# A change to a kernel

A Trainium2 kernel in raw Bass. Each change is traced through the code before it is run; then its result is given, and at the end why.

## The inputs

From the reference program:

~~~python
D_MODEL = 1024
BATCH = 1
SEQ = 1024
DEPTH = 4
DEC_BATCH = 8
DEC_SEQ = 1
PAST_LEN = 1024
PAGE_SIZE = 128
N_MIXERS = 3
N_LAYERS_A = (DEPTH + 2) // 3
N_LAYERS_B = (DEPTH + 1) // 3
N_LAYERS_C = DEPTH // 3
NORM_EPS = 1e-6
LN_EPS = 1e-5
A_EXPAND = 2
D_A = A_EXPAND * D_MODEL
CHUNK = 128
A_GROUPS = 4
HEAD_DIM = 64
N_HEADS = D_MODEL // HEAD_DIM
N_KV_HEADS = N_HEADS // 8
Q_PER_KV = N_HEADS // N_KV_HEADS
WINDOW = 128
ROPE_THETA = 10000.0
D_RNN = D_MODEL
C_BLOCKS = 4
C_BLOCK_W = D_RNN // C_BLOCKS
CONV_W = 4
LRU_C = 8.0
kernel_name = 'hybrid_gmlp_swa_rglru_decode_step'
~~~

The reference program's inputs, by name, type and shape:

~~~text
x_prompt: float32 [1, 1024, 1024]
x_sample: float32 [8, 1, 1024]
cache_b_k: float32 [1, 8, 128, 2, 64]
cache_b_v: float32 [1, 8, 128, 2, 64]
state_c_conv: float32 [1, 8, 3, 1024]
state_c_h: float32 [1, 8, 1024]
norm_pre: float32 [4, 1024]
norm_post: float32 [4, 1024]
a_w_in: float32 [2, 1024, 6144]
a_ln_g: float32 [2, 2048]
a_ln_b: float32 [2, 2048]
a_w_s: float32 [2, 4, 128, 128]
a_b_s: float32 [2, 4, 128]
a_w_out: float32 [2, 2048, 1024]
b_w_in: float32 [1, 1024, 2304]
b_sinks: float32 [1, 16]
b_w_out: float32 [1, 1024, 1024]
c_w_in: float32 [1, 1024, 2048]
c_conv_w: float32 [1, 4, 1024]
c_conv_b: float32 [1, 1024]
c_w_a: float32 [1, 4, 256, 256]
c_b_a: float32 [1, 1024]
c_w_x: float32 [1, 4, 256, 256]
c_b_x: float32 [1, 1024]
c_lam: float32 [1, 1024]
c_w_out: float32 [1, 1024, 1024]
~~~

## The kernel

This version passes the check below. Parts that the changes do not touch are left out, as marked.

~~~python
from contextlib import ExitStack
import numpy as np
import concourse.bass as bass
from concourse import mybir
F32 = mybir.dt.float32
F32R = mybir.dt.float32r
ALU = mybir.AluOpType
ACT = mybir.ActivationFunctionType
AX = mybir.AxisListType
P = 128
D = 1024
KT = D // P
# ... lines 13 to 15 left out
CH = 3
CW = NT // CH
# ... lines 18 to 21 left out
WIN = 128
# ... lines 23 to 25 left out
W_RING = 3
SCALE = HD ** -0.5
A_EARLY = 3
LAST = KT - 3
TRIPLE = ((0, 0), (1, 0), (2, 0), (0, 1), (0, 2), (1, 1), (2, 1), (1, 2), (2, 2))
SQ_RING = 15
X_PARTS = (4, 2, 2)
A_PLAIN = 6
A_PAIRS = (3 * MA - A_PLAIN) // 2
# ... lines 35 to 38 left out
N_OPS = 7
# ... lines 40 to 43 left out
        self.result = 0
        self.plain = 0
    def take(self, units, results, plain):
        at = self.unit, self.result, self.plain
# ... lines 48 to 53 left out
        self.sem, self.base = sem, base
    def at(self, n):
        return self.sem, n + self.base
# ... lines 57 to 75 left out
def build(nc, io):
    with ExitStack() as ctx:
# ... lines 78 to 80 left out
        W_AT = base
# ... lines 82 to 85 left out
        def at(name, offset, shape, dtype=F32):
            size = 4
            for n in shape[1:]:
                size *= n
            assert offset + size <= END, (name, offset + size - END)
            return nc.alloc_sbuf_tensor_at(name, shape, dtype, offset=offset)
# ... lines 92 to 99 left out
        w_hi = at("w_hi", W_AT, [P, W_RING, 8, P], F32R)
        w_raw = at("w_raw", W_AT + W_RING * 4096, [P, W_RING, 8, P])
        w_lo = at("w_lo", W_AT + W_RING * 4096, [P, W_RING, 8, P], F32R)
        x = at("x", X_AT, [P, KT, NT])
        rx = keep("rx", [P, NT])
        sq_at = small[0]
        sqt = keep("sqt", [P, NT])
        ssq = keep("ssq", [P, NT])
        vt = at("vt", sq_at, [P, NBLK, P])
        ident = keep("ident", [P, P])
        ones = keep("ones", [P, P])
        decay_t = keep("decay_t", [P, 6, KT])
        g_pre = keep("g_pre", [P, 4, KT])
        g_post = keep("g_post", [P, 4, KT])
# ... lines 114 to 116 left out
        eps = keep("eps", [P, 8])
# ... lines 118 to 122 left out
        sq_own = at("sq_own", a_at + 2592, [P, CW])
        ps = ctx.enter_context(nc.psum_tensor("ps", [P, 8, 512], F32))
        w_loaded = [sem(f"w_loaded{j}") for j in range(W_RING)]
        w_hi_done, w_lo_done = sem("w_hi_done"), sem("w_lo_done")
        w_first, w_first_high, w_first_low = sem("w_first"), sem("w_first_high"), sem("w_first_low")
        result = sem("result")
        evac = [sem("evac0"), sem("evac1")]
# ... lines 130 to 133 left out
        x_own = [sem(f"x_own{c}") for c in range(CH)]
# ... lines 135 to 139 left out
        layers = []
# ... lines 141 to 307 left out
        final = sem("final")
# ... lines 309 to 316 left out
        def part(c):
            return slice(c * CW, (c + 1) * CW)
# ... lines 319 to 325 left out
        for L in layers:
# ... lines 327 to 334 left out
        def ring(u):
            return ordinal[u] % W_RING
        def weighed(u):
            return ordinal[u] + 1
# ... lines 339 to 346 left out
        T_PLACE = {"t1": (0, FIRST), "t3": (0, SECOND), "t2": (HT, SECOND), "t4": (HT, FIRST)}
        def t_raw(name, j):
            k0, cols = T_PLACE[name]
# ... lines 350 to 381 left out
        def triple_done(L, j, c):
            return 3 * (L.r1 - 3) + TRIPLE.index((j, c)) + 1
        def triple_slot(j):
            return (j + 1) % 2
        def squared(L, j, c):
            return L.ysq_done.at(LAST + TRIPLE.index((j, c)) + 1)
        def summed(L, j, c):
# ... lines 389 to 394 stand in the diff
        STEP_PIECES = {0: ((2, 0, KT),), 1: ((3, 0, HALF),), 2: ((3, HALF, KT), (4, 0, KT)),
                       18: ((28, 0, HALF),), 19: ((28, HALF, KT), (29, 0, KT)), 20: ((30, 0, HALF),), 21: ((30, HALF, KT), (31, 0, KT)),
                       22: ((32, 0, HALF),), 23: ((32, HALF, KT),), 24: ((33, 0, KT), (34, 0, HALF)), 25: ((34, HALF, KT),), 26: ((35, 0, KT),)}
        def step_pieces(i):
            if i in STEP_PIECES or i > 18:
                return STEP_PIECES.get(i, ())
            return tuple((p, 0, KT) for p in range(1 + 3 * i // 2, 1 + 3 * (i + 1) // 2))
        def pieces_ended(entries):
            return [p for p, _, end in entries if end == KT]
# ... lines 404 to 416 left out
        def _(sp):
            def weights(u):
                if ordinal[u] >= W_RING:
                    sp.wait_ge(result, results_at_end[ordinal[u] - W_RING])
                sp.dma_start(w_raw[:, ring(u)], io["wu"][u].rearrange("p (k m) -> p k m", m=P)
                             ).then_inc(w_loaded[ring(u)], 16)
            def x_load(c, g):
                ks = slice(g * KT // X_PARTS[c], (g + 1) * KT // X_PARTS[c])
                sp.dma_start(x[:, ks, part(c)], io["xt"].rearrange("k p n -> p k n")[:, ks, part(c)]).then_inc(x_in[c][g], 16)
            for half in range(2):
                ks = slice(4 * half, 4 * half + 4)
# ... lines 428 to 439 left out
            sp.dma_start(g_post[:], io["g_post"]).then_inc(consts, 16)
# ... lines 441 to 462 left out
            def x_back(L, tiles=range(KT)):
# ... lines 464 to 471 left out
            def pairs(L):
# ... lines 473 to 531 left out
                last = N_OPS * (A_PAIRS - 1)
                for first, done in ((0, 3), (4, 3), (8, 5)):
                    sp.wait_ge(*L.prod.at(last + done))
                    for m in range(first, first + 4):
                        y_load(m)
                sp.wait_ge(*L.prod.at(last + 7))
# ... lines 538 to 543 left out
            for L, prev in zip(layers, [None] + layers):
                while u < L.u1:
# ... lines 546 to 554 left out
                    if u == L.u0 + 2 and prev is not None:
                        for c in range(CH):
                            sp.wait_ge(*prev.x_new.at(KT * c + KT))
                            sp.dma_start(io["x_save"].rearrange("k p n -> p k n")[:, :, part(c)], x[:, :, part(c)]
                                         ).then_inc(x_saved, 16)
                    if u == L.u0 + 3 and L.kind != "a":
                        if prev is not None:
                            sp.wait_ge(*L.x_saved.at(16 * CH))
                        sp.wait_ge(*L.h_done.at(CH * KT))
                        sp.wait_ge(*L.sq_done.at(CH * KT))
# ... lines 565 to 576 left out
                    if L.kind == "b" and u == L.u0 + 5:
                        sp.wait_ge(*L.k_rot.at(1))
                        sp.dma_start(io["kp"], L.kf[:, T - WIN:T]).then_inc(L.kout.sem, 16)
                        sp.dma_start(io["ks"][:, WIN - 1, :], L.kf[:, T:NT]).then_inc(L.kout.sem, 16)
                        sp.dma_start(io["ks"][:, 0:WIN - 1, :], io["kct"][:, 1:WIN, :]).then_inc(L.kout.sem, 16)
# ... lines 582 to 586 left out
                    if L.kind == "b" and u == L.u1 - KT + 2:
                        sp.wait_ge(*L.Hh.at(STEPS))
                        sp.wait_ge(*L.y_lo_done.at(1))
                        sp.wait_ge(*L.kout.at(16 * 6))
                        x_back(L)
                    if L.kind == "b" and u == L.u0 + 8:
                        sp.wait_ge(*L.vtok_done.at(2))
# ... lines 594 to 605 stand in the diff
                for i in range(STEPS):
                    p = i % 2
                    pool.wait_ge(*L.X.at(i + 1))
                    if i == 0:
                        nc.gpsimd.memset(L.minus[:], -1.0)
                        nc.gpsimd.drain()
                    nc.gpsimd.tensor_tensor(L.rq[:, p], L.mx[:, p, 2, :], L.mx[:, p, 3, :], ALU.add)
# ... lines 613 to 621 left out
        def _(pe):
# ... lines 623 to 636 left out
            def unit(w, slot, u, r, hi, lo, ready=None, free=None, between=None):
                pe.wait_ge(w_lo_done, weighed(u))
                if r >= 2:
                    pe.wait_ge(evac[slot], 3 * (r // 2))
                mm = product(slot, w, hi, lo, ready, free, between)
                if free is not None:
                    nc.tensor.drain().then_inc(result, 3)
                else:
                    mm.then_inc(result, 3)
            def piece_of(slot, u, ch, hi, lo, halfway=None):
                for k in range(KT):
                    if halfway is not None and k == KT // 2:
                        halfway()
                    for t, (wt, mv) in enumerate(((w_hi, hi), (w_hi, lo), (w_lo, hi))):
                        mm = nc.tensor.matmul(ps[:, 3 * slot + ch, 0:CW], wt[:, ring(u), k, :], mv[:, k, part(ch)],
                                              start=(k == 0 and t == 0), stop=(k == KT - 1 and t == 2))
                return mm
            def unit_by_parts(u, r, hi, lo, spread=None):
                pe.wait_ge(w_lo_done, weighed(u))
                for ch in range(CH):
                    if spread is not None and ch == 1:
                        spread(2)
                    pe.wait_ge(evac[r % 2], 3 * (r // 2) - 2 + ch)
                    piece_of(r % 2, u, ch, hi, lo).then_inc(result, 1)
# ... lines 661 to 666 left out
            def post(L, c):
                if c:
                    pe.wait_ge(*L.yroot.at(c))
                pe.wait_ge(*summed(L, 1, c))
                pe.wait_ge(*squared(L, 2, c))
                nc.tensor.matmul(ps[:, 6, 0:CW], ones[:, :], ssq[:, part(c)], start=True, stop=False)
                nc.tensor.matmul(ps[:, 6, 0:CW], ones[:, :], rx[:, part(c)], start=False, stop=True).then_inc(L.yssq_mm.sem, 1)
            def last_triple(L, hi, lo):
                u, r = L.u1 - 3, L.r1 - 3
                def piece(j, c):
                    slot = triple_slot(j)
# ... lines 678 to 692 stand in the diff
                    for t, (wt, mv) in enumerate(((w_hi, L.h_hi), (w_lo, L.h_hi), (w_hi, L.h_lo))):
                        if t == 2:
                            pe.wait_ge(*L.h_done.at(KT * c + k + 1))
                        mm = nc.tensor.matmul(ps[:, 3 * j + c, 0:CW], wt[:, ring(u + j), k, :], mv[:, k, part(c)],
                                              start=(k == 0 and t == 0), stop=(k == KT - 1 and t == 2))
                    return mm
                def square_sum(k, c):
# ... lines 700 to 702 left out
                    if k == 3:
                        if c == 1 and prev is not None:
                            pe.wait_ge(*prev.yroot.at(CH))
                        if c == 2:
                            pe.wait_ge(*L.root.at(1))
# ... lines 708 to 711 left out
                def spread_sum(c):
                    pe.wait_ge(*L.sq_copy.at(c + 1))
                    nc.tensor.matmul(ps[:, 7 - c % 2, 0:CW], ones[:, :], rx[:, part(c)], start=True, stop=True).then_inc(L.ssq_mm.sem, 1)
                if prev is None:
                    pe.wait_ge(w_first_low, 1)
                else:
                    pe.wait_ge(w_lo_done, weighed(u))
                for c in range(CH):
                    for j in range(2):
                        if r:
                            pe.wait_ge(evac[j], 3 * (r // 2) + (emptied(2, c) - 6 if j == triple_slot(2) else c - 2))
                    if c == 0:
                        for k in range(KT):
                            pe.wait_ge(*L.hi_done.at(k + 1))
                            if prev is None and k == 4:
                                pe.wait_ge(w_lo_done, 1)
                            mm = products(0, k, 0)
                            if k == KT - 1:
                                mm.then_inc(result, 1)
                            square_sum(k, 0)
                        pe.wait_ge(w_lo_done, weighed(u + 1))
                        for k in range(KT):
                            mm = products(1, k, 0)
                        mm.then_inc(result, 1)
# ... lines 736 to 738 left out
                    else:
                        for k in range(KT):
                            pe.wait_ge(*L.hi_done.at(KT * c + k + 1))
                            for j in range(2):
                                mm = products(j, k, c)
                                if k == KT - 1:
                                    mm.then_inc(result, 1)
# ... lines 746 to 750 left out
            def layer_a(L):
# ... lines 752 to 755 left out
                pe.wait_ge(*L.root.at(CH))
# ... lines 757 to 773 left out
                def layer_sums(c):
# ... lines 775 to 779 left out
                    nc.tensor.matmul(ps[:, 7, 0:CW], ones[:, :], ssq[:, part(c)], start=True, stop=True).then_inc(L.stat_mm.sem, 1)
                def tokens(i, ch):
# ... lines 782 to 787 left out
                    ks, cols = {0: (low_k, half), 3: (high_k, half), 5: (low_k, other), 6: (high_k, other)}[i]
                    return L.h_hi[:, ks, cols], L.h_lo[:, ks, cols]
                def bank_free(p, i):
                    turned = p == A_PAIRS - 1
                    if i == 0:
                        pe.wait_ge(*L.comb.at(4 * p - (1 if turned else 3))) if p else pe.wait_ge(evac[0], 3 * ((r + A_PLAIN) // 2))
                    elif i == 1:
                        pe.wait_ge(*L.comb.at(4 * p - (3 if turned else 1))) if p else pe.wait_ge(evac[1], 3 * ((r + A_PLAIN) // 2))
# ... lines 796 to 805 left out
                def pair_product(p, i):
# ... lines 807 to 813 left out
                    for k in range(HT):
                        for ch in range(2):
                            for t in range(3):
                                hi, lo = tokens(i, ch)
# ... lines 818 to 833 left out
                first = L.y_hi, Tiles([(L.y_lo, k) for k in range(KT)])
                pe.wait_ge(*L.comb.at(4 * A_PAIRS - 1))
                unit(ring(u), 0, u, r, *first, lambda k: L.y_low.at(k + 1))
                pe.wait_ge(*L.comb.at(4 * A_PAIRS))
                unit(ring(u + 1), 1, u + 1, r + 1, *first)
                turn(MA - 1)
                unit(ring(u + 2), 0, u + 2, r + 2, *first)
                mixing(MA - 1)
                unit(ring(u + 3), 1, u + 3, r + 3, *first)
                later_units(2, KT, u, r, *first)
                u, r = u + KT, r + KT
# ... lines 845 to 851 stand in the diff
                def __getitem__(self, key):
                    a, k, c_ = key
                    t, m = self.places[k]
                    return t[a, m, c_]
            def layer_b(L):
                u, r = L.u0, L.r0
                pe.wait_ge(*L.vf_done.at(1))
                pe.wait_ge(*L.root.at(CH))
# ... lines 860 to 867 left out
                def piece(p, first=0, end=KT):
                    w, ch = u + piece_unit(p), piece_part(p)
                    if ch == 0 and first == 0:
                        pe.wait_ge(w_lo_done, weighed(w))
                    if first == 0:
                        if p >= 2:
                            pe.wait_ge(*L.piece_read.at(p - 1))
                        else:
                            pe.wait_ge(evac[0], 3 * ((r + 6) // 2))
# ... lines 877 to 880 left out
                    if end == KT:
                        mm.then_inc(result, 1)
                def scores(i):
# ... lines 884 to 886 left out
                    if i == 0:
                        pe.wait_ge(*L.kset.at(1))
                        pe.wait_ge(evac[0], 3 * ((r + 6) // 2))
                        pe.wait_ge(evac[1], 3 * ((r + 6) // 2))
# ... lines 891 to 926 left out
                def out_part(j, ch, ks):
                    w, slot = u + 18 + j, j % 2
# ... lines 929 to 959 left out
                for i in range(STEPS):
# ... lines 961 to 975 left out
                    if i == STEPS - 1:
                        pe.wait_ge(w_lo_done, weighed(u + 19))
# ... lines 978 to 1002 left out
                for j in range(2):
                    out_part(j, 2, range(KT)).then_inc(result, 3)
                later_units(1, LAST, u + 18, r + 18, L.y_hi, L.y_lo)
                last_triple(L, L.y_hi, L.y_lo)
            def layer_c(L):
# ... lines 1008 to 1013 left out
                def gate_unit(n):
                    u_ = u + KT + 3 * n
                    first = L.gate_result(2 * n, 0)
                    pe.wait_ge(w_lo_done, weighed(u_))
                    pe.wait_ge(*L.xsplit.at(2 * n + 2))
                    for q in range(4):
                        slot = (first + q) % 2
                        pe.wait_ge(evac[slot], 3 * ((first + q) // 2))
# ... lines 1022 to 1027 left out
                        mm.then_inc(result, 3)
# ... lines 1029 to 1032 left out
                units(LAST, u + KT + 12, r + KT + 24, L.y_hi, L.y_lo, lambda k: L.y_lo_done.at(k + 1))
                last_triple(L, L.y_hi, L.y_lo)
            pe.wait_ge(setup, 1)
            for L, prev in zip(layers, [None] + layers):
                first_pair(L, prev)
                if L.kind == "a":
                    layer_a(L)
                elif L.kind == "b":
# ... lines 1041 to 1047 stand in the diff
            nc.scalar.preload_act_table_set("natural_log_exp_and_others")
            def w_high(u):
                if u < N_UNITS:
                    act.wait_ge(w_loaded[ring(u)], 16 * (ordinal[u] // W_RING + 1))
                    nc.scalar.activation(w_hi[:, ring(u)], w_raw[:, ring(u)], ACT.Copy).then_inc(w_hi_done, 1)
            def cross(prev, L):
                def out_squares(j, c):
                    slot = triple_slot(j)
                    if prev.kind == "a":
                        if j == 2:
                            act.wait_ge(result, triple_done(prev, j, c))
                            act.dma_start(x[:, 2:2 + A_EARLY, part(c)], prev.saved.rearrange("k p n -> p k n")[:, 2:2 + A_EARLY, part(c)]
                                          ).then_inc(x_own[c], 16)
                        act.wait_ge(*prev.acc_done.at(LAST + TRIPLE.index((j, c)) + 1))
                        src = prev.acc[:, LAST + j, part(c)]
                    else:
                        act.wait_ge(result, triple_done(prev, j, c))
                        src = ps[:, 3 * slot + c, 0:CW]
                    if j < 2 and (j, c) != (0, 0):
                        squares = [t for t in TRIPLE if t[0] < 2]
                        act.wait_ge(*summed(prev, *squares[squares.index((j, c)) - 1]))
                    nc.scalar.activation(rx[:, part(c)] if j == 2 else sq_own[:, :], src, ACT.Square).then_inc(prev.ysq_done.sem, 1)
                    gain = g_post[:, prev.i, LAST + j:LAST + j + 1]
                    if prev.kind == "a":
                        nc.scalar.activation(src, src, ACT.Copy, scale=gain)
                    else:
                        nc.scalar.activation(prev.acc[:, LAST + j, part(c)], src, ACT.Copy, scale=gain).then_inc(evac[slot], 1)
                def inverse_root(c, sums, signal, copies=1):
                    nc.scalar.activation(rx[:, part(c)], sums, ACT.Ln, scale=1.0 / (copies * D), bias=eps[:, 0:1])
                    nc.scalar.drain()
                    nc.scalar.activation(rx[:, part(c)], rx[:, part(c)], ACT.Exp, scale=-0.5).then_inc(signal.sem, 1)
                def root_post(c):
                    act.wait_ge(*prev.yssq_mm.at(c + 1))
                    inverse_root(c, ps[:, 6, 0:CW], prev.yroot)
                def copy_sums(c):
                    act.wait_ge(*L.sq_sum.at(c + 1))
                    nc.scalar.activation(rx[:, part(c)], ps[:, 7 - c % 2, 0:CW], ACT.Copy).then_inc(L.sq_copy.sem, 1)
# ... lines 1085 to 1087 left out
                def tiles(c, ks):
                    for k in ks:
                        if prev is None:
                            act.wait_ge(x_in[c][k * X_PARTS[c] // KT], 16)
                        else:
                            act.wait_ge(*prev.x_new.at(KT * c + k + 1))
                        nc.scalar.activation(L.h_hi[:, k, part(c)], x[:, k, part(c)], ACT.Copy, scale=g_pre[:, L.i, k:k + 1]
                                             ).then_inc(L.hi_done.sem, 1)
                        n = KT * c + k - SQ_RING
                        if n >= 0:
                            act.wait_ge(*(L.sq_sum.at(n // KT + 1) if n % KT >= 4 else L.sq_used.at(n // KT + 1)))
                        nc.scalar.activation(square_place(L, c, k), x[:, k, part(c)], ACT.Square).then_inc(L.sq_done.sem, 1)
                if prev is not None:
                    nc.scalar.preload_act_table_set("natural_log_exp_and_others")
                if prev is None:
# ... lines 1103 to 1105 left out
                    nc.scalar.activation(w_hi[:, 0, 0:4], w_raw[:, 0, 0:4], ACT.Copy).then_inc(w_first_high, 1)
                    tiles(0, range(0, 2))
                    act.wait_ge(w_loaded[0], 16)
                    nc.scalar.activation(w_hi[:, 0, 4:8], w_raw[:, 0, 4:8], ACT.Copy).then_inc(w_hi_done, 1)
                    tiles(0, range(2, 4))
                    w_high(1)
# ... lines 1112 to 1122 stand in the diff
                    out_squares(0, 1)
                    root_post(0)
                    h_tiles(0, range(0, 2))
                    out_squares(0, 2)
                    h_tiles(0, range(2, 4))
                    out_squares(1, 1)
                    next_weight(0)
                    h_tiles(0, range(4, 6))
                    out_squares(2, 1)
                    h_tiles(0, range(6, KT))
                    root_post(1)
                    h_tiles(1, range(0, 1))
                    next_weight(1)
                    out_squares(1, 2)
# ... lines 1137 to 1144 stand in the diff
                if L is not None:
                    if prev is None:
                        tiles(1, range(0, 6))
                        copy_sums(0)
                        tiles(1, range(6, 7))
                    w_high(L.u0 + 2)
                    tiles(1, range(7, KT))
                    root_pre(0)
                    tiles(2, range(0, 2))
                    copy_sums(1)
                    tiles(2, range(2, KT))
                    root_pre(1)
                    copy_sums(2)
                    if L.kind == "a":
                        act.wait_ge(*L.h_done.at(CH * KT))
                        if L.i:
                            act.wait_ge(*L.x_saved.at(16 * CH))
                        for k in range(HT):
# ... lines 1163 to 1168 stand in the diff
            def out_single(L, r):
                for m in range(LAST):
                    w_high(L.u1 - KT + m + 2)
                    act.wait_ge(result, 3 * (r + m + 1))
                    nc.scalar.activation(chunks(L.acc[:, m, :]), psum_result((r + m) % 2), ACT.Copy, scale=g_post[:, L.i, m:m + 1])
                    act.wait_ge(*L.yssq_done.at(m)) if m else None
                    nc.scalar.activation(chunks(sqt[:]), psum_result((r + m) % 2), ACT.Square).then_inc(L.ysq_done.sem, 1)
                    nc.scalar.drain().then_inc(evac[(r + m) % 2], 3)
            def layer_a(L):
                def t_high(n):
                    name, j = T_ORDER[n]
                    act.wait_ge(*L.t_sum.at(SUMS_AT[name][j]))
                    if n == 6:
                        act.wait_ge(result, 3 * (L.r0 + A_PLAIN))
                    nc.scalar.activation(t_part(L, False, name, j), t_raw(name, j), ACT.Copy).then_inc(L.t_high.sem, 1)
# ... lines 1184 to 1187 left out
                def square(n):
                    if n:
                        act.wait_ge(*L.vsum_done.at(2 * n))
                    nc.scalar.activation(sqt[:], v_tile(L, V_ORDER[n]), ACT.Square).then_inc(L.vsq.sem, 1)
                def operand_high(s_):
# ... lines 1193 to 1203 left out
                    else:
                        act.wait_ge(result, 3 * (L.r0 + (5 if i == 0 else A_PLAIN)))
                    nc.scalar.activation(L.op_hi[i][:], operand_raw(L, s_)[:], ACT.Copy).then_inc(L.op_high.sem, 1)
                def copy_first(p):
# ... lines 1208 to 1212 left out
                    nc.scalar.activation(halves(L.partial[:]), banks(pair_bank(p, 0)), ACT.Copy).then_inc(L.copied.sem, 1)
                def copy_second(p):
# ... lines 1215 to 1222 left out
                    elif m == 1:
                        act.wait_ge(*L.stat_mm.at(2 * CH))
                    else:
                        act.wait_ge(*L.ug_done.at(m - 1))
                    nc.scalar.activation(halves(two[:, SECOND]), banks(pair_bank(p, 1)), ACT.Copy).then_inc(L.copied.sem, 1)
                def copy_third(p):
                    two = pair_tiles(L, p)[1]
                    act.wait_ge(*L.prod.at(N_OPS * p + 3))
                    nc.scalar.activation(halves(two[:, FIRST]), banks(pair_bank(p, 2)), ACT.Copy).then_inc(L.copied.sem, 1)
# ... lines 1232 to 1367 left out
            def layer_b(L):
# ... lines 1369 to 1407 left out
                def exps(i):
                    p = i % 2
                    act.wait_ge(*L.B.at(i + 1))
                    for h in range(4):
                        nc.scalar.activation(L.sc[:, p, h, :], L.sc[:, p, h, :], ACT.Exp, scale=-1.0,
                                             bias=L.mx[:, p, 0, h:h + 1], accum_out=L.mx[:, p, 2, h:h + 1])
# ... lines 1414 to 1422 left out
                def highs(i):
                    qd, n = divmod(i, NBLK)
                    cols = slice(n * WIN, (n + 1) * WIN)
# ... lines 1426 to 1464 left out
            def layer_c(L):
# ... lines 1466 to 1473 left out
                def conv_high(n):
                    act.wait_ge(*L.conv_done.at(2 * n + 2))
                    for t in range(2):
                        nc.scalar.activation(L.xc_hi[:, t, :], L.xc[:, 2 * n + t, :], ACT.Copy).then_inc(L.xh.sem, 1)
                def gate(m, q, dst, vec):
                    res = L.gate_result(m, q)
                    act.wait_ge(result, 3 * (res + 1))
                    nc.scalar.activation(chunks(dst[:, m % 2, :]), psum_result(res % 2), ACT.Sigmoid, bias=cvec[:, vec, m:m + 1])
                    nc.scalar.drain().then_inc(evac[res % 2], 3)
# ... lines 1483 to 1508 left out
                for n in range(4):
# ... lines 1510 to 1526 left out
                    w_high(L.u0 + KT + 3 * n + 3)
                    silu(m)
                    y_high(m)
                silu(KT - 1)
                y_high(KT - 1)
                w_high(L.u0 + KT + 13)
                out_single(L, L.r0 + KT + 24)
# ... lines 1534 to 1540 stand in the diff
            V.memset(ones[:], 1.0)
            V.memset(eps[:, 0:1], 1e-6)
            V.memset(eps[:, 1:2], 1e-5)
            V.drain().then_inc(setup, 1)
            dve.wait_ge(gains, 16)
            def w_low(u):
                if u < N_UNITS:
                    dve.wait_ge(w_hi_done, weighed(u))
                    V.tensor_tensor(w_lo[:, ring(u)], w_raw[:, ring(u)], w_hi[:, ring(u)], ALU.subtract
                                    ).then_inc(w_lo_done, 1)
            def token_sum(L, name, q):
# ... lines 1552 to 1555 left out
                else:
                    def row(of):
                        k0, cols = T_PLACE[of]
# ... lines 1559 to 1565 left out
            def cross(prev, L):
                def out_add(j, c):
                    if prev.kind == "a":
                        slot = triple_slot(j)
                        dve.wait_ge(result, triple_done(prev, j, c))
                        acc = prev.acc[:, LAST + j, part(c)]
                        V.tensor_tensor(acc, ps[:, 3 * slot + c, 0:CW], acc, ALU.add)
                        V.drain().then_inc(evac[slot], 1)
                        V.drain().then_inc(prev.acc_done.sem, 1)
                def out_sum(j, c):
                    dve.wait_ge(*squared(prev, j, c))
                    V.tensor_tensor(ssq[:, part(c)], ssq[:, part(c)], sq_own[:, :], ALU.add).then_inc(prev.yssq_done.sem, 1)
                    V.drain()
# ... lines 1579 to 1583 left out
                def tiles(c, ks):
                    if prev is None:
                        for k in ks:
                            low(c, k)
                        return
                    for k in ks[::2]:
                        if k == 0:
                            dve.wait_ge(*prev.yroot.at(c + 1))
                            dve.wait_ge(*prev.x_back.at(16 * (KT - A_EARLY if prev.kind == "a" else KT)))
                        if k == 2 and prev.kind == "a":
                            dve.wait_ge(x_own[c], 16 * (prev.j + 1))
                        acc = prev.acc[:, k:k + 2, part(c)]
                        V.tensor_tensor(acc, acc, rx[:, part(c)].rearrange("p (o n) -> p o n", o=1).to_broadcast([P, 2, CW]), ALU.mult)
                        V.drain()
                        V.tensor_tensor(x[:, k:k + 2, part(c)], x[:, k:k + 2, part(c)], acc, ALU.add).then_inc(prev.x_new.sem, 2)
                        if k:
                            low(c, k - 2)
                            low(c, k - 1)
                        if k == KT - 2:
# ... lines 1603 to 1644 stand in the diff
                    for j in range(2):
                        V.tensor_tensor(L.first[j][:, part(c)], ps[:, 3 * j + c, 0:CW], rx[:, part(c)], ALU.mult).then_inc(evac[j], 1)
                if prev is None:
                    dve.wait_ge(w_first_high, 1)
                    V.tensor_tensor(w_lo[:, 0, 0:4], w_raw[:, 0, 0:4], w_hi[:, 0, 0:4], ALU.subtract).then_inc(w_first_low, 1)
                    tiles(0, range(0, 2))
                    dve.wait_ge(w_hi_done, 1)
                    V.tensor_tensor(w_lo[:, 0, 4:8], w_raw[:, 0, 4:8], w_hi[:, 0, 4:8], ALU.subtract).then_inc(w_lo_done, 1)
                    tiles(0, range(2, 4))
                    w_low(1)
                    tiles(0, range(4, KT))
                else:
# ... lines 1657 to 1665 stand in the diff
                    out_add(1, 0)
                    out_sum(1, 0)
                    out_add(2, 0)
                    out_add(0, 1)
                    out_sum(0, 1)
                    tiles(0, range(0, 2))
                    out_add(0, 2)
                    tiles(0, range(2, 4))
                    out_sum(0, 2)
                    out_add(1, 1)
# ... lines 1676 to 1686 left out
                tiles(1, range(0 if prev is None else 4, KT))
                if L is not None:
                    w_low(L.u0 + 2)
                tiles(2, range(KT))
                if L is not None:
                    first_reads(0)
                    first_reads(1)
                    if L.kind == "a":
                        token_sums(L, "t1")
# ... lines 1696 to 1701 stand in the diff
                else:
                    V.tensor_tensor(total[:], total[:], part, ALU.add)
            def read(out, slot, r):
                dve.wait_ge(result, 3 * r)
                V.tensor_tensor(chunks(out), psum_result(slot), chunks(rx[:]), ALU.mult)
                V.drain().then_inc(evac[slot], 3)
            def decay_constants(L):
                dve.wait_ge(*L.sp_e.at(1))
                V.tensor_scalar(L.sp[:, 2], L.sp[:, 0], 2.0, None, ALU.add)
# ... lines 1711 to 1732 left out
            def yssq(L):
                for m in range(LAST):
                    w_low(L.u1 - KT + m + 2)
                    dve.wait_ge(*L.ysq_done.at(m + 1))
                    add_up(ssq, sqt[:], m == 0)
                    V.drain().then_inc(L.yssq_done.sem, 1)
# ... lines 1739 to 1976 left out
            def layer_b(L):
# ... lines 1978 to 2028 left out
                def cols(n):
# ... lines 2030 to 2180 left out
            def layer_c(L):
# ... lines 2182 to 2250 left out
                for n in range(4):
# ... lines 2252 to 2266 left out
                    w_low(L.u0 + KT + 3 * n + 3)
# ... lines 2268 to 2270 left out
                recur(KT - 1)
                gated(KT - 1)
                low(KT - 1)
                w_low(L.u0 + KT + 13)
                yssq(L)
# ... lines 2276 to 2282 stand in the diff
    "wst": (2, P, 4, P), "bs": (2, 4, P), "corner": (2, 4),
    "cos": (P, NT), "sin": (P, NT), "sink": (1, NH), "sink_s": (P, 2), "sel": (P, NH + 4), "mask": (P, 2, 2 * WIN), "dx": (NS, NS, NH),
    "kct": (P, WIN, NS), "kcb": (P, NS, WIN), "vct": (NS, WIN, P),
    "st": (P, KT, CONV - 1, NS), "h0": (P, KT, NS),
}
OUTS = {
    "y": (KT, P, NT), "av": (2, P, MA, NS), "kp": (P, WIN), "vp": (WIN, P), "ks": (P, WIN, NS), "vs": (NS, WIN, P),
# ... lines 2290 to 2357 left out
    io, arrays = {}, {}
# ... lines 2359 to 2361 left out
        io[name] = nc.dram_tensor("in_" + name, shape, F32, kind="ExternalInput").ap()
    for name, shape in OUTS.items():
        io[name] = nc.dram_tensor("out_" + name, shape, F32, kind="ExternalOutput").ap()
# ... lines 2365 to 2386 left out
~~~

## The check

Each version is built for the chip and then run in the instruction-level simulator with its race detector on. The run must end, and the outputs must be finite and agree with the reference within bounds. A version can fail by a data race, a semaphore race, a deadlock, NaN or inf, wrong values, a read of memory that it has not written, or a refusal by the build. The simulator fills memory that was never written with NaN and refuses most reads of bytes that still belong to an earlier tile. The race detector takes semaphore waits and drains, with what follows from them, as order. Queue order serves between TensorE's matmuls and transposes, except in the row-tile case below; on another engine it does not order a compute instruction's write after an earlier compute instruction's read, whatever the distance. It also counts as data races, when nothing orders them, two engines on one PSUM bank and 32-partition quadrant, reads included; two matmuls from different row tiles of one tiling mode into one bank and quadrant; and two Pool instructions in which different Q7 cores both read or both write the same 16 partitions, the cores being counted from each operand's start partition. A wait on an engine's compute instruction covers its earlier compute instructions. Most reads of SBUF or PSUM bytes last written under another tensor's name are refused, padding included.

## Change 1, to the kernel above

~~~diff
--- before.py
+++ after.py
@@ -389,6 +389,24 @@
             return L.yssq_done.at(LAST + [t for t in TRIPLE if t[0] < 2].index((j, c)) + 1)
         def emptied(j, c):
             return [t for t in TRIPLE if triple_slot(t[0]) == triple_slot(j)].index((j, c)) + 1
+        Z = layers[-1]
+        QH = CW // 2
+        LAST_PIECES = ((0, 0), (1, 0), (2, 0), (0, 1), (1, 1), (2, 1), (0, 2), (1, 2), (2, 2), (2, 3))
+        def last_cols(j, c):
+            if j < 2 or c < 2:
+                return part(c)
+            return slice(2 * CW + (c - 2) * QH, 2 * CW + (c - 1) * QH)
+        def last_sums(c):
+            return ps[:, 7 if c == 3 else 6, 0:CW if c < 2 else QH]
+        def last_done(j, c):
+            return 3 * (Z.r1 - 3) + LAST_PIECES.index((j, c)) + 1
+        def last_squared(j, c):
+            return Z.ysq_done.at(LAST + LAST_PIECES.index((j, c)) + 1)
+        def last_summed(j, c):
+            return Z.yssq_done.at(LAST + [t for t in LAST_PIECES if t[0] < 2].index((j, c)) + 1)
+        def last_emptied(j, c):
+            return [t for t in LAST_PIECES if triple_slot(t[0]) == triple_slot(j)].index((j, c)) + 1
+        LAST_GROUPS = ((0, 0, 4), (0, 4, 8), (1, 0, 4), (1, 4, 6), (1, 6, 8), (2, 0, 4), (2, 4, 8), (3, 0, 4), (3, 4, 8))
         STEPS = 4 * NBLK
         LATE = 30
         HALF = KT // 2
@@ -594,12 +612,11 @@
                         sp.dma_start(io["vp"], L.vtok[:, NBLK, :]).then_inc(L.kout.sem, 16)
                         sp.dma_start(io["vs"][:, WIN - 1, :], L.v8[0:NS, :]).then_inc(L.kout.sem, 16)
                     u += 1
-            Y_GROUPS = ((0, 0, 4), (0, 4, 8), (1, 0, 4), (1, 4, 8), (2, 0, 4), (2, 4, 6), (2, 6, 8))
-            for c, k0, k1 in Y_GROUPS:
-                ks = slice(k0, k1)
-                sp.wait_ge(*layers[-1].x_new.at(KT * c + k1))
-                sp.dma_start(io["y"].rearrange("k p n -> p k n")[:, ks, part(c)], x[:, ks, part(c)]).then_inc(final, 16)
-            sp.wait_ge(final, 16 * len(Y_GROUPS))
+            for n, (c, k0, k1) in enumerate(LAST_GROUPS):
+                ks, cols = slice(k0, k1), last_cols(2, c)
+                sp.wait_ge(*Z.x_new.at(sum(g[2] - g[1] for g in LAST_GROUPS[:n + 1])))
+                sp.dma_start(io["y"].rearrange("k p n -> p k n")[:, ks, cols], x[:, ks, cols]).then_inc(final, 16)
+            sp.wait_ge(final, 16 * len(LAST_GROUPS))
         @block.gpsimd
         def _(pool):
             def normals(L):
@@ -678,15 +695,49 @@
                     if c == 0:
                         pe.wait_ge(w_lo_done, weighed(u + j))
                     pe.wait_ge(evac[slot], 3 * (r // 2) + emptied(0, c) if j == 2 else 3 * ((r + j) // 2))
-                    sum_inside = last and (j, c) == (1, 2)
-                    piece_of(slot, u + j, c, hi, lo, (lambda: post(L, 1)) if sum_inside else None).then_inc(result, 1)
-                last = L is layers[-1]
+                    piece_of(slot, u + j, c, hi, lo).then_inc(result, 1)
                 for j, c in TRIPLE:
                     piece(j, c)
                     if (j, c) == (0, 1):
                         post(L, 0)
-                    if (j, c) == (1, 2) and not last:
+                    if (j, c) == (1, 2):
                         post(L, 1)
+            def last_units(hi, lo):
+                u, r = Z.u1 - 3, Z.r1 - 3
+                def total_sum(c):
+                    if c in (1, 2):
+                        pe.wait_ge(*Z.yroot.at(c))
+                    pe.wait_ge(*last_summed(1, min(c, 2)))
+                    nc.tensor.matmul(last_sums(c), ones[:, :], ssq[:, last_cols(2, c)], start=True, stop=False)
+                def own_sum(c):
+                    pe.wait_ge(*last_squared(2, c))
+                    nc.tensor.matmul(last_sums(c), ones[:, :], rx[:, last_cols(2, c)], start=False, stop=True).then_inc(Z.yssq_mm.sem, 1)
+                for j, c in LAST_PIECES:
+                    slot, cols = triple_slot(j), last_cols(j, c)
+                    if c == 0:
+                        pe.wait_ge(w_lo_done, weighed(u + j))
+                    if c == 3:
+                        pe.wait_ge(evac[triple_slot(1)], 3 * ((r + 1) // 2) + 2)
+                    elif j == 2:
+                        pe.wait_ge(evac[slot], 3 * (r // 2) + last_emptied(0, c))
+                    else:
+                        pe.wait_ge(evac[slot], 3 * ((r + j) // 2))
+                    out = ps[:, 3 * triple_slot(1), 0:QH] if c == 3 else ps[:, 3 * slot + c, 0:cols.stop - cols.start]
+                    for k in range(KT):
+                        if j == 0 and c and k == KT // 2:
+                            total_sum(c - 1)
+                            own_sum(c - 1)
+                        if c == 3 and k == KT - 2:
+                            total_sum(2)
+                            own_sum(2)
+                            total_sum(3)
+                        for t, (wt, mv) in enumerate(((w_hi, hi), (w_hi, lo), (w_lo, hi))):
+                            mm = nc.tensor.matmul(out, wt[:, ring(u + j), k, :], mv[:, k, cols],
+                                                  start=(k == 0 and t == 0), stop=(k == KT - 1 and t == 2))
+                    mm.then_inc(result, 1)
+                for _ in range(4):
+                    nc.tensor.matmul(ps[:, 3 * triple_slot(1) + 1, 0:P], ones[:, :], ones[:, :], start=True, stop=True)
+                own_sum(3)
             def first_pair(L, prev):
                 u, r = L.u0, L.r0
                 def products(j, k, c):
@@ -845,7 +896,10 @@
                 second = (Tiles([(L.y_hi_x, k) if k < A_EARLY else (L.y_hi, k) for k in range(KT)]),
                           Tiles([(L.y_lo, KT + k) for k in range(KT)]))
                 units(LAST, u, r, *second, lambda k: L.y_low.at(KT + k + 1))
-                last_triple(L, *second)
+                if L is Z:
+                    last_units(*second)
+                else:
+                    last_triple(L, *second)
             class Tiles:
                 def __init__(self, places):
                     self.places = places
@@ -1041,7 +1095,6 @@
                     layer_b(L)
                 else:
                     layer_c(L)
-            post(layers[-1], 2)
         @block.scalar
         def _(act):
             act.dma_start(g_pre[:], io["g_pre"]).then_inc(gains, 16)
@@ -1112,11 +1165,9 @@
                     tiles(0, range(4, KT))
                 else:
                     def h_tiles(c, ks):
-                        if L is not None:
-                            tiles(c, ks)
+                        tiles(c, ks)
                     def next_weight(j):
-                        if L is not None:
-                            w_high(L.u0 + j)
+                        w_high(L.u0 + j)
                     w_high(prev.u1 - 1)
                     for j in range(3):
                         out_squares(j, 0)
@@ -1137,8 +1188,7 @@
                     h_tiles(1, range(1, 2))
                     out_squares(2, 2)
                     h_tiles(1, range(2, 4))
-                    if L is not None:
-                        copy_sums(0)
+                    copy_sums(0)
                     h_tiles(1, range(4, 6))
                     root_post(2)
                     h_tiles(1, range(6, 7))
@@ -1163,6 +1213,39 @@
                             nc.scalar.activation(x[:, k, :], x[:, k, :], ACT.Copy, scale=g_pre[:, L.i, k:k + 1]).then_inc(L.t_scaled.sem, 1)
                     root_pre(2)
                     w_high(L.u0 + 3)
+            def last_squares():
+                def out_squares(j, c):
+                    n, cols = LAST_PIECES.index((j, c)), last_cols(j, c)
+                    if j == 2:
+                        act.wait_ge(result, last_done(j, c))
+                        act.dma_start(x[:, 2:2 + A_EARLY, cols], Z.saved.rearrange("k p n -> p k n")[:, 2:2 + A_EARLY, cols]
+                                      ).then_inc(x_own[c % 3], 16)
+                    act.wait_ge(*Z.acc_done.at(LAST + n + 1))
+                    if j < 2 and n:
+                        squares = [t for t in LAST_PIECES if t[0] < 2]
+                        act.wait_ge(*last_summed(*squares[squares.index((j, c)) - 1]))
+                    own = Z.acc[:, LAST + j, cols]
+                    nc.scalar.activation(rx[:, cols] if j == 2 else sq_own[:, :], own, ACT.Square).then_inc(Z.ysq_done.sem, 1)
+                    nc.scalar.activation(own, own, ACT.Copy, scale=g_post[:, Z.i, LAST + j:LAST + j + 1])
+                def root(c):
+                    cols = last_cols(2, c)
+                    act.wait_ge(*Z.yssq_mm.at(c + 1))
+                    nc.scalar.activation(rx[:, cols], last_sums(c), ACT.Ln, scale=1.0 / D, bias=eps[:, 0:1])
+                    nc.scalar.drain()
+                    nc.scalar.activation(rx[:, cols], rx[:, cols], ACT.Exp, scale=-0.5).then_inc(Z.yroot.sem, 1)
+                nc.scalar.preload_act_table_set("natural_log_exp_and_others")
+                w_high(Z.u1 - 1)
+                for j in range(3):
+                    out_squares(j, 0)
+                root(0)
+                for j in range(3):
+                    out_squares(j, 1)
+                root(1)
+                for j in range(3):
+                    out_squares(j, 2)
+                root(2)
+                out_squares(2, 3)
+                root(3)
             def x_back(L, tiles=range(KT)):
                 for k in tiles:
                     act.dma_start(x[:, k, :], L.saved[k]).then_inc(L.x_back.sem, 16)
@@ -1534,7 +1617,7 @@
             for L, prev in zip(layers, [None] + layers):
                 cross(prev, L)
                 (layer_a if L.kind == "a" else layer_b if L.kind == "b" else layer_c)(L)
-            cross(layers[-1], None)
+            last_squares()
         @block.vector
         def _(dve):
             V = nc.vector
@@ -1603,42 +1686,6 @@
                             V.drain()
                             low(c, k)
                             low(c, k + 1)
-                def last_tiles(c, first):
-                    dve.wait_ge(*prev.yroot.at(c + 1))
-                    acc = prev.acc[:, first:first + 4, part(c)]
-                    V.tensor_tensor(acc, acc, rx[:, part(c)].rearrange("p (o n) -> p o n", o=1).to_broadcast([P, 4, CW]), ALU.mult)
-                    V.drain()
-                    if first == 0:
-                        dve.wait_ge(*prev.x_back.at(16 * (KT - A_EARLY)))
-                        dve.wait_ge(x_own[c], 16 * (prev.j + 1))
-                    step = 2 if (c, first) == (CH - 1, 4) else 4
-                    for k in range(first, first + 4, step):
-                        ks = slice(k, k + step)
-                        V.tensor_tensor(x[:, ks, part(c)], x[:, ks, part(c)], prev.acc[:, ks, part(c)], ALU.add
-                                        ).then_inc(prev.x_new.sem, step)
-                def last_cross():
-                    out_add(0, 0)
-                    w_low(prev.u1 - 1)
-                    out_sum(0, 0)
-                    out_add(1, 0)
-                    out_sum(1, 0)
-                    out_add(2, 0)
-                    out_add(0, 1)
-                    out_sum(0, 1)
-                    last_tiles(0, 0)
-                    out_add(0, 2)
-                    out_sum(0, 2)
-                    out_add(1, 1)
-                    out_sum(1, 1)
-                    last_tiles(0, 4)
-                    out_add(2, 1)
-                    out_add(1, 2)
-                    last_tiles(1, 0)
-                    out_sum(1, 2)
-                    out_add(2, 2)
-                    last_tiles(1, 4)
-                    last_tiles(2, 0)
-                    last_tiles(2, 4)
                 def first_reads(c):
                     dve.wait_ge(*L.root.at(c + 1))
                     dve.wait_ge(result, pair_done(L.r0, 1, c))
@@ -1657,9 +1704,6 @@
                     def next_weight(j):
                         if L is not None:
                             w_low(L.u0 + j)
-                    if L is None:
-                        last_cross()
-                        return
                     out_add(0, 0)
                     w_low(prev.u1 - 1)
                     out_sum(0, 0)
@@ -1696,6 +1740,55 @@
                     first_reads(2)
                     w_low(L.u0 + 3)
                     V.drain()
+            def last_adds():
+                def out_add(j, c):
+                    cols = last_cols(j, c)
+                    slot = triple_slot(1 if c == 3 else j)
+                    dve.wait_ge(result, last_done(j, c))
+                    own = Z.acc[:, LAST + j, cols]
+                    V.tensor_tensor(own, ps[:, 3 * slot + c % 3, 0:cols.stop - cols.start], own, ALU.add)
+                    V.drain().then_inc(evac[slot], 1)
+                    V.drain().then_inc(Z.acc_done.sem, 1)
+                def out_sum(j, c):
+                    dve.wait_ge(*last_squared(j, c))
+                    V.tensor_tensor(ssq[:, part(c)], ssq[:, part(c)], sq_own[:, :], ALU.add).then_inc(Z.yssq_done.sem, 1)
+                    V.drain()
+                def group(n):
+                    c, k0, k1 = LAST_GROUPS[n]
+                    ks, cols = slice(k0, k1), last_cols(2, c)
+                    dve.wait_ge(*Z.yroot.at(c + 1))
+                    own = Z.acc[:, ks, cols]
+                    V.tensor_tensor(own, own, rx[:, cols].rearrange("p (o n) -> p o n", o=1).to_broadcast([P, k1 - k0, cols.stop - cols.start]),
+                                    ALU.mult)
+                    V.drain()
+                    if k0 == 0:
+                        dve.wait_ge(*Z.x_back.at(16 * (KT - A_EARLY)))
+                        dve.wait_ge(x_own[c % 3], 16 * (Z.j + 1 + c // 3))
+                    V.tensor_tensor(x[:, ks, cols], x[:, ks, cols], own, ALU.add).then_inc(Z.x_new.sem, k1 - k0)
+                out_add(0, 0)
+                w_low(Z.u1 - 1)
+                out_sum(0, 0)
+                out_add(1, 0)
+                out_sum(1, 0)
+                out_add(2, 0)
+                out_add(0, 1)
+                out_sum(0, 1)
+                group(0)
+                out_add(1, 1)
+                out_sum(1, 1)
+                group(1)
+                out_add(2, 1)
+                out_add(0, 2)
+                out_sum(0, 2)
+                group(2)
+                out_add(1, 2)
+                group(3)
+                out_sum(1, 2)
+                out_add(2, 2)
+                group(4)
+                out_add(2, 3)
+                for n in range(5, len(LAST_GROUPS)):
+                    group(n)
             def add_up(total, part, first):
                 if first:
                     V.tensor_copy(total[:], part)
@@ -2276,7 +2369,7 @@
             for L, prev in zip(layers, [None] + layers):
                 cross(prev, L)
                 (layer_a if L.kind == "a" else layer_b if L.kind == "b" else layer_c)(L)
-            cross(layers[-1], None)
+            last_adds()
 INS = {
     "xt": (KT, P, NT), "wu": (N_UNITS, P, 8 * P), "ident": (P, P), "tri": (P, P),
     "g_pre": (P, 4, KT), "g_post": (P, 4, KT), "ln_g": (P, 2, MA), "ln_b": (P, 2, MA), "cvec": (P, 8, KT),
~~~

### Trace

1. The hunks, in order.
- Helpers: `Z`, `QH`, ten `LAST_PIECES`, columns, banks, counts and nine `LAST_GROUPS`.
- SP: nine output DMAs from `x` on `Z.x_new` and `final`.
- PE: `last_triple` loses its last-layer branch. `last_units` is new: banks 0-5 for pieces, 6 and 7 for sums, four extra matmuls into bank 1. `layer_a` chooses between the two, and the trailing `post(layers[-1], 2)` goes.
- ACT: `cross` always has an `L`. `last_squares` writes `sq_own`, `rx`, `Z.acc` and loads `x[:, 2:5]` on `x_own`.
- DVE: `last_tiles` and `last_cross` go. `last_adds` works on `Z.acc`, `ssq`, `x`, `evac`, `acc_done`, `yssq_done` and `x_new`.

2. Shapes. NT is 1024 + 8 = 1032, CW is 344, QH is 172. `last_cols(2,2)` is 688:860 and `last_cols(2,3)` is 860:1032; j < 2 with c = 2 keeps 688:1032. Both halves tile the third part exactly. The PSUM outputs of the pieces and sums have 344 or 172 fp32 columns, under the 512 of a bank. `sq_own` is [P, 344] and is written only for j < 2, always 344 wide. `rx[:, cols]` and `own` agree at 172. The broadcast has shape [P, k1-k0, width], equal to `own`. No SBUF is added.

3. Do the counts follow the issue order? PE emits (0,0),(1,0),(2,0),(0,1),(1,1),(2,1),(0,2),(1,2),(2,2),(2,3), one `result` each, base+1 to base+10. DVE `out_add` calls come in that same order, giving `acc_done` LAST+1 to LAST+10. ACT runs three per c, then (2,3): `ysq_done` in the same order. `out_sum` runs (0,0),(1,0),(0,1),(1,1),(0,2),(1,2), matching the j < 2 filter in `last_summed`. The counts agree. The tenth `result` has no later layer whose base it could shift.

4. PSUM slots. `triple_slot` gives j=0 and j=2 slot 1 (banks 3-5), j=1 slot 0 (banks 0-2). Increments of `evac[1]`: (0,0)→1, (2,0)→2, (0,1)→3, (2,1)→4, (0,2)→5, (2,2)→6. Piece (2,0) waits for +1, (2,1) for +3, (2,2) for +5: each is the read of (0,c) in its own bank. For `evac[0]`: (1,0)→1, (1,1)→2, (1,2)→3, (2,3)→4. Piece (2,3) writes bank 0 and waits for +2, so the drained reads of banks 0 and 1 are over. Its own read uses `3 * slot + c % 3` = bank 0. The bank it writes is the bank DVE reads.

5. Can the four extra matmuls meet a reader in bank 1? They follow (2,3), whose wait of +2 covers the DVE read of (1,1). DVE at that time can read only bank 0. No clash, and nothing reads their result. `ones` was filled before `setup`.

6. Bank 6: `total_sum(1)` waits for `yroot` 1 and `total_sum(2)` for `yroot` 2, so ACT's `Ln` read is finished each time. Bank 7 is opened by `total_sum(3)` with no `yroot` wait. Could an old reader of bank 7 still be active? Just before it, `own_sum(2)` waits for ACT's `ysq_done` LAST+9, and `total_sum` waits for DVE's `yssq_done` LAST+6. Each wait covers that engine's earlier compute instructions; GpSimd cannot touch PSUM, as the Trainium skill's page "PSUM — Partial Sum Buffer" states. Every old reader is covered.

7. Does interleaving sums damage the open group in bank 0? That same page says a first matmul clears bits in its own bank over the written quadrants, and matmuls otherwise accumulate by those bits. The open groups sit in banks 0, 6 and 7. The bank 7 group remains open over the extra matmuls in bank 1. No sum loses a term: `ssq` supplies squares of the first seven tiles, `rx` the eighth, and the scale is 1/D.

8. `sq_own` reuse: (1,0) waits for summed (0,0), (0,1) for summed (1,0), and (1,2) for summed (0,2). `ssq` is drained after each addition, and its part is complete before PE reads. `rx[:, cols]` is squared by ACT, read by PE, then overwritten by `Ln` after `yssq_mm` c+1; `Exp` has a drain in front. The first square into `rx` waits for DVE's `acc_done`, which covers earlier DVE reads of `rx`.

9. In `Z.acc`, ACT squares `own` and then scales it. Could the later copy overtake the square's read? The operands coincide element for element on one engine that processes strictly in FIFO order; this pair is textually the instruction pair from the unmodified `cross` for a kind-a layer, with no neighbour changed between the two. DVE multiplies only after `yroot` c+1, issued after the scaling of all three tiles at those columns. For groups 5 and 6, tiles 5 and 6 were scaled over 688:1032 and tile 7 over 688:860, all before `root(2)`. Tile 7 at 860:1032 is disjoint and waits for `yroot` 4.

10. Reload over operands. The `x_own` DMA writes `x[:, 2:5, cols]`, the early y tiles' place; the alias lines are left out. At c=2 it starts after (2,2), with (2,3) still reading columns 860:1032. The load writes 688:860 only, and all pieces over those columns precede it. The fourth load waits for (2,3). Under the column-for-column mapping that the per-part loads of the original also require, the bytes are disjoint.

11. Does the second use of `x_own[0]` race? Z.j is 1, so the earlier kind-a layer left 16. Load c=0 brings 32, load c=3 brings 48. Group 0 waits for 32, group 7 for 16*(1+1+1) = 48. The danger named in "DMA: Bandwidth & Descriptors" of the Trainium skill is two DMAs in flight on one semaphore. DVE passes the wait for 32 in `group(0)` before `out_add(1,1)`, whose `acc_done` ACT waits for in `out_squares(1,1)`, long before it issues load c=3. The first load has fully landed by then, and 48 needs every increment.

12. Deadlock run. PE in (0,1) at k=4 needs squared (2,0): available from an earlier piece. ACT `root(0)` follows, then squares (0,1); DVE `group(0)` gets `yroot` 1. PE in (0,2) at k=4 needs summed (1,1) and squared (2,1); DVE reaches `out_add(2,1)` before waiting for (0,2). `group(2)` needs `yroot` 2, made from that sum. At (2,3), k=6, PE needs summed (1,2), preceded on DVE by groups 2 and 3, and squared (2,2), after `out_add(2,2)`. ACT then gets `root(2)`; DVE's `group(4)` needs only `yroot` 2 and moves to `out_add(2,3)`. `own_sum(3)` follows, `root(3)`, then groups 7 and 8. No cycle. `w_high` and `w_low` of `Z.u1 - 1` keep their early places.

13. Output. Groups are issued 0 to 8; `x_new` climbs 4, 8, 12, 14, 16, 20, 24, 28, 32, the very cumulative sums SP uses. Tile 4 in a k0=4 group is covered by the `x_own` wait of the k0=0 group with the same c; `x_back` 80 covers five tiles. `final` ends at 144.

14. Weighing: the riskiest new accesses are the bank 7 sum beside bank 6 and the second load on `x_own[0]`. `own_sum(2)`'s `ysq_done` wait with the `last_summed` wait closes the first, `act.wait_ge(*Z.acc_done.at(LAST + n + 1))` the second. No fault was found, so the forecast is a pass, with residual doubt over the unseen alias layout.

Verdict before the run: it passes the check (chance of passing: 88 in 100).

### Result

The version passed the check. It also gave the right result on a Trainium2 chip.

## Why change 1 passed

A near version failed with a semaphore race:

~~~text
SemaphoreRace: DVE (I-26958) waits for semaphore $124 x_own2 >= 32, which can be met by Activation (I-22155) (incremented it to 32) and also by Activation (I-22164) (incremented it to 48): on hardware the wait may pass after either.
~~~

From that version to this one:

~~~diff
--- before.py
+++ after.py
@@ -1220,5 +1220,5 @@
                         act.wait_ge(result, last_done(j, c))
                         act.dma_start(x[:, 2:2 + A_EARLY, cols], Z.saved.rearrange("k p n -> p k n")[:, 2:2 + A_EARLY, cols]
-                                      ).then_inc(x_own[min(c, 2)], 16)
+                                      ).then_inc(x_own[c % 3], 16)
                     act.wait_ge(*Z.acc_done.at(LAST + n + 1))
                     if j < 2 and n:
@@ -1764,5 +1764,5 @@
                     if k0 == 0:
                         dve.wait_ge(*Z.x_back.at(16 * (KT - A_EARLY)))
-                        dve.wait_ge(x_own[min(c, 2)], 16 * (Z.j + 1 + c // 3))
+                        dve.wait_ge(x_own[c % 3], 16 * (Z.j + 1 + c // 3))
                     V.tensor_tensor(x[:, ks, cols], x[:, ks, cols], own, ALU.add).then_inc(Z.x_new.sem, k1 - k0)
                 out_add(0, 0)
~~~

The easiest break is the split of the last third into two column halves: that makes four loads of `x[:, 2:2 + A_EARLY, cols]` with only three `x_own` semaphores. The line that keeps it right is `.then_inc(x_own[c % 3], 16)`, matched by `dve.wait_ge(x_own[c % 3], 16 * (Z.j + 1 + c // 3))`. Load c = 3 takes `x_own[0]`. `group(0)` meets its 32 before DVE runs `out_add(1, 1)`. ACT waits for the resulting `acc_done`, LAST + 5, in `out_squares(1, 1)`, well before it issues load c = 3. So only load c = 0 can meet the wait for 32, and `group(7)` waits for 48.

The near version used `x_own[min(c, 2)]`, so loads c = 2 and c = 3 shared `x_own2`. DVE waits there for 32 in `group(5)`, after `out_add(2, 3)`. ACT issues load c = 3 once piece (2,3) is done, and nothing orders that after the DVE wait or after the increments of load c = 2. The message names this wait and increments to 32 and 48; I-22155 is likely load c = 2 and I-22164 load c = 3. The rule, a wait that different increments can meet, is the check's and the message's. The DMA page adds that a second load's early engine completions can fill the count before the first has landed.

The trace in hindsight. The forecast was right. Step 11 decided it, with the counts 32 and 48 and the ordering through `out_add(1,1)`; it names the hazard that the near version met.

Step 9 is false where it closes the scaling after the square with "one engine that processes strictly in FIFO order": the check says that off TensorE queue order does not order a write after an earlier read. The pass shows this same-element pair is accepted, not why.

Step 7 covers only the group in bank 0; sums are also inserted in pieces (0,1), bank 4, and (0,2), bank 5. All these banks differ from 6 and 7, so its conclusion stands.

Step 10 rested on left-out alias lines, and step 2 took NT from a left-out line. The result settles both doubts.

To carry over. When a load is split into more pieces than there are semaphores, give the extra piece a semaphore whose previous wait has provably passed, or whose increments counted by that wait have provably arrived, by a chain of waits, before the new DMA is issued.
